# A change to a kernel

A Trainium2 kernel in Tile for eight cores. Each change is traced through the code before it is run; then its result is given, and at the end why.

## The inputs

From the reference program:

~~~python
D_MODEL = 2048
BATCH = 1
SEQ = 256
DEPTH = 2
HEAD_DIM = 128
ROPE_THETA = 10000.0
Q_BLK = 128
NSA_HEADS = 8
NSA_KV_HEADS = 2
NSA_GROUP = NSA_HEADS // NSA_KV_HEADS
CMP_LEN = 32
CMP_STRIDE = 16
SEL_LEN = 64
SEL_TOPK = 16
WIN = 512
SEL_FORCE = 1.0e4
SB_HEADS = 8
DIFF_HEADS = 8
LAMBDA_STD = 0.1
N_EVEN = (DEPTH + 1) // 2
N_ODD = DEPTH // 2
DEEPNORM_ALPHA = (2.0 * DEPTH) ** 0.25
DEEPNORM_BETA = (8.0 * DEPTH) ** -0.25
LN_EPS = 1e-5
RMS_EPS = 1e-5
A_Q = NSA_HEADS * HEAD_DIM
A_KV = NSA_KV_HEADS * HEAD_DIM
A_GATES = 3 * NSA_HEADS
B_W = SB_HEADS * HEAD_DIM
EVEN_SIZES = (A_Q, A_KV, A_KV, A_KV, A_KV, A_KV, A_KV, A_GATES, A_Q, B_W, B_W, B_W, B_W)
EVEN_IN = A_Q + 6 * A_KV + A_GATES + A_Q + 4 * B_W
EVEN_OUT = A_Q + B_W
C_W = DIFF_HEADS * 2 * HEAD_DIM
ODD_SIZES = (C_W, C_W, C_W, C_W)
ODD_IN = 4 * C_W
ODD_OUT = C_W
kernel_name = 'hybrid_nsa_stickbreak_diffattn_deepnorm'
_drawn_inputs = setup_float32
def setup_float32(seed: int = 0) -> dict:
    key = jax.random.key(0)
    k = jax.random.split(key, 24)
    nrm = lambda kk, shape, sc: jax.random.normal(kk, shape, jnp.float32) * sc
    d = HEAD_DIM
    return {
        'x': nrm(k[0], (BATCH, SEQ, D_MODEL), 1.0),
        'ev_w_in': nrm(k[1], (N_EVEN, D_MODEL, EVEN_IN), D_MODEL ** -0.5),
        'ev_pe_k': nrm(k[2], (N_EVEN, CMP_LEN, d), 0.1),
        'ev_pe_v': nrm(k[3], (N_EVEN, CMP_LEN, d), 0.1),
        'ev_w1_k': nrm(k[4], (N_EVEN, CMP_LEN * d, d), (CMP_LEN * d) ** -0.5),
        'ev_w2_k': nrm(k[5], (N_EVEN, d, d), d ** -0.5),
        'ev_w1_v': nrm(k[6], (N_EVEN, CMP_LEN * d, d), (CMP_LEN * d) ** -0.5),
        'ev_w2_v': nrm(k[7], (N_EVEN, d, d), d ** -0.5),
        'ev_w_out': nrm(k[8], (N_EVEN, EVEN_OUT, D_MODEL), EVEN_OUT ** -0.5 * DEEPNORM_BETA),
        'ev_ln_g': 1.0 + nrm(k[9], (N_EVEN, D_MODEL), 0.02),
        'ev_ln_b': nrm(k[10], (N_EVEN, D_MODEL), 0.02),
        'od_w_in': nrm(k[11], (N_ODD, D_MODEL, ODD_IN), D_MODEL ** -0.5),
        'od_lq1': nrm(k[12], (N_ODD, d), LAMBDA_STD),
        'od_lk1': nrm(k[13], (N_ODD, d), LAMBDA_STD),
        'od_lq2': nrm(k[14], (N_ODD, d), LAMBDA_STD),
        'od_lk2': nrm(k[15], (N_ODD, d), LAMBDA_STD),
        'od_gn_g': 1.0 + nrm(k[16], (N_ODD, DIFF_HEADS * 2 * d), 0.02),
        'od_w_out': nrm(k[17], (N_ODD, ODD_OUT, D_MODEL), ODD_OUT ** -0.5 * DEEPNORM_BETA),
        'od_ln_g': 1.0 + nrm(k[18], (N_ODD, D_MODEL), 0.02),
        'od_ln_b': nrm(k[19], (N_ODD, D_MODEL), 0.02),
    }
def setup_float32(seed=0):
    import zlib
    import numpy as np
    out = dict(_drawn_inputs(seed))
    spreads = {}
    factors = {'ev_pe_k': 8.0,
     'ev_pe_v': 8.0,
     'ev_w1_k': 7.295,
     'ev_w2_k': 7.713,
     'ev_ln_g': 2.714,
     'od_lq1': 3.571,
     'od_lk1': 3.935,
     'od_lq2': 5.347,
     'od_lk2': 5.36,
     'od_gn_g': 8.0,
     'od_ln_g': 2.843,
     'od_ln_b': 2.913}
    for name, (base, spread) in spreads.items():
        noise = np.random.default_rng([zlib.crc32(name.encode()), seed]).standard_normal(out[name].shape)
        drawn = base * np.exp(spread * noise) if base else spread * noise
        out[name] = __import__('jax').numpy.asarray(drawn.astype(out[name].dtype))
    for name, factor in factors.items():
        out[name] = (out[name] * factor).astype(out[name].dtype)
    return out
def setup_inputs():
    return {k: jnp.asarray(v).astype(jnp.bfloat16) for k, v in setup_float32(0).items()}
~~~

## The kernel

This version passes the check below. Parts that the changes do not touch are left out, as marked.

~~~python
import math
import numpy as np
import ml_dtypes
from concourse import mybir, bass
import concourse.tile as tile
from concourse.libnrt import PhysicalAddress, get_dma_mask_from_physical, logical_to_physical_core_id
BF = mybir.dt.bfloat16
F32 = mybir.dt.float32
AF = mybir.ActivationFunctionType
ALU = mybir.AluOpType
AX = mybir.AxisListType
GROUPS = [list(range(8))]
CORES = ("core_a", "core_b", "hbm")
ALPHA = (2.0 * 2) ** 0.25
EPS = 1e-5
PE, DVE, ACT, POOL = mybir.EngineType.PE, mybir.EngineType.DVE, mybir.EngineType.Activation, mybir.EngineType.Pool
SCALE = 128 ** -0.5
LAM_INIT = 0.8 - 0.6 * math.exp(-0.3)
NEG = -1.0e30
PARTS = (((0, 4), (4, 8)), ((0, 4), (4, 6), (6, 8)))
def input_shard_spec():
    return {
        "ev_pe_k": (None, CORES, None),
        "ev_pe_v": (None, CORES, None),
        "ev_w1_k": (None, CORES, None),
        "ev_w1_v": (None, CORES, None),
        "ev_w_out": (None, None, CORES),
        "od_w_out": (None, None, CORES),
        "od_gn_g": (None, CORES),
        "od_ln_g": (None, CORES),
        "od_ln_b": (None, CORES),
    }
def _tables():
    t = np.arange(256, dtype=np.float64)
    inv = 10000.0 ** (-np.arange(0, 128, 2) / 128.0)
    ang = t[None, :] * inv[:, None]
    tab = np.stack([np.concatenate([np.cos(ang)] * 2, 0), np.concatenate([np.sin(ang)] * 2, 0)], 1)
    return tab.reshape(128, 512).astype(ml_dtypes.bfloat16)
def kernel(tc, ins, outs):
# ... lines 40 to 42 left out
    def after(inst, *others):
        for o in others:
            tc.add_manual_dep(inst.ins, o.ins.name, mybir.DependencyInfo(mybir.DependencyClass.Sync, mybir.DependencyReason.DATA),
                              reason="load order")
    def behind(inst, *others):
        for o in others:
            tc.add_manual_dep(inst.ins, o.ins.name, mybir.DependencyInfo(mybir.DependencyClass.NoSync, mybir.DependencyReason.SCHED_ONLY),
                              reason="engine order")
        return inst
    with tc.sbuf_pool(name="sb", bufs=1) as sb, tc.psum_pool(name="psum", bufs=8) as psp, \
            tc.sbuf_pool(name="wk", bufs=2) as wk, tc.manual_schedule(engines={PE, DVE, ACT, POOL}):
        def ps(shape=(128, 512), dt=F32):
            return psp.tile(list(shape), dt, name="ps", tag="ps")
        xn = sb.tile([128, 2, 2048], BF, name="xn", tag="xnw")
# ... lines 57 to 61 left out
        def C(name):
            return consts[name][:]
        def fill(name, cols, value):
            consts[name] = sb.tile([128, cols], BF, name="c_" + name)
            nc.gpsimd.memset(consts[name][:], value)
            return consts[name]
        def select(dst, src, pattern, op, value, base, mult):
            nc.gpsimd.affine_select(dst, src, pattern, op, value, base=base, channel_multiplier=mult)
        ones = fill("ones", 128, 1.0)
        small = sb.tile([128, 128], BF, name="small")
# ... lines 72 to 74 left out
        cs = sb.tile([128, 2, 256], BF, name="cs")
# ... lines 76 to 79 left out
        w_kv = sb.tile([128, 16, 256], BF, name="w_kv", tag="wkv")
        for h in range(4):
            nc.sync.dma_start(out=w_kv[:, 4 * h:4 * h + 4], in_=evw[:, 4 * h:4 * h + 4, bass.ds(pid * 195 + 1024, 256)])
        w_T = sb.tile([128, 2, 16, 256], BF, name="w_T", tag="w_T")
        w_N = sb.tile([128, 16, 256], BF, name="w_N", tag="w_N")
        pair, odd = pid // 2, pid % 2
        def block(base):
            return pair * 256 + odd * (base[1] - base[0]) + base[0]
        def load_T(s, base, h):
            return nc.sync.dma_start(out=w_T[:, s, 8 * h:8 * h + 8], in_=evw[:, 8 * h:8 * h + 8, bass.ds(block(base), 256)])
        def load_N(h):
            return nc.sync.dma_start(out=w_N[:, 8 * h:8 * h + 8, :], in_=evw[:, 8 * h:8 * h + 8, bass.ds(block((5656, 2584)), 256)])
# ... lines 92 to 101 left out
        w1 = sb.tile([128, 2, 4, 128], BF, name="w1")
        w2 = sb.tile([128, 2, 128], BF, name="w2")
        xo = sb.tile([128, 2, 256], BF, name="xo")
        lq = sb.tile([4, 128], BF, name="lq")
        g2b = sb.tile([128, 2, 256], BF, name="g2b")
        wo1 = sb.tile([128, 16, 256], BF, name="wo1", tag="wkv")
        w_o = sb.tile([128, 4, 16, 256], BF, name="w_o")
        wo2 = sb.tile([128, 16, 256], BF, name="wo2", tag="xnw")
        odw = ins["od_w_in"][0].rearrange("(k p) c -> p k c", p=128)
        def loads(gate, *which):
            for d in which:
                after(d(), gate)
        def ld(out, in_):
            return lambda: nc.sync.dma_start(out=out, in_=in_)
# ... lines 116 to 125 left out
        kv_mine = sb.tile([128, 2, 195], BF, name="kv_mine")
        kv_all = sb.tile([128, 2, 8, 195], BF, name="kv_all")
        h_mine = sb.tile([128, 60], F32, name="h_mine")
        h_all = sb.tile([128, 8, 60], F32, name="h_all")
        ob_T = sb.tile([128, 256], BF, name="ob_T")
        ob_all = sb.tile([128, 8, 256], BF, name="ob_all")
        oa_T = sb.tile([128, 256], BF, name="oa_T")
        oa_all = sb.tile([128, 8, 256], BF, name="oa_all")
        gz = sb.tile([128, 2, 256], BF, name="gz")
        gz_all = sb.tile([128, 8, 2, 258], BF, name="gz_all")
        st_mine = sb.tile([1, 512], F32, name="st_mine")
        st_all = sb.tile([8, 512], F32, name="st_all")
        o1_T = sb.tile([128, 2, 2, 128], BF, name="o1_T")
        o1_all0 = sb.tile([128, 2, 8, 128], BF, name="o1_all0")
        o1_all1 = sb.tile([128, 2, 8, 128], BF, name="o1_all1")
        bs_mine = sb.tile([128, 2, 6], F32, name="bs_mine")
        bs_all = sb.tile([128, 2, 8, 6], F32, name="bs_all")
        f_mine = sb.tile([128, 2, 256], BF, name="f_mine")
        f_all = sb.tile([128, 2, 8, 256], BF, name="f_all")
        nc.vector.memset(f_all[:], 0.0)
        RX = [sb.tile([128, 2, 256], BF, name="rx%d" % i) for i in range(3)]
        EX = [sb.tile([128, 2, 256], BF, name="ex%d" % i) for i in range(3)]
        with tc.collective(replica_groups=GROUPS, sems=21,
# ... lines 149 to 163 left out
            identf = sb.tile([128, 128], F32, name="identf")
# ... lines 165 to 167 left out
            mhalf = sb.tile([128, 2], F32, name="mhalf")
            nc.gpsimd.memset(mhalf[:], -0.5)
            gbr = sb.tile([128, 2, 256], BF, name="gbr")
            gbc = sb.tile([128, 2, 2, 128], BF, name="gbc")
            nc.gpsimd.memset(gbc[:], 0.0)
            R = sb.tile([128, 256], BF, name="R")
            epsc = sb.tile([128, 1], F32, name="epsc")
            nc.gpsimd.memset(epsc[:], EPS)
            def gather(dst, src, pat):
                sem = sems.pop(0)
                inc = cc.remote_dma_broadcast_einops(dst[:], src[:], remote_sem=sem, repeat=pat)
                cc.wait_inc(sem, inc, acquire=[dst[:]])
            def swap(i):
                sem = sems.pop(0)
                for arm in tc.SwitchCoreId([mybir.EngineType.Pool], n=512):
                    r = arm.logical % 8
                    phys = [logical_to_physical_core_id(arm.logical - r + q, arm.node_id_4, trn_type="TRN2") for q in (r, r ^ 1)]
                    tr = []
                    for q, p, lanes in ((r, phys[0], 0x00ff), (r ^ 1, phys[1], 0xff00)):
                        to = PhysicalAddress.from_phys(p)
                        tr.append(bass.RemoteDMATransfer(
                            dma_engine_mask=get_dma_mask_from_physical(phys[0], p) & lanes, srcs=[RX[i][:, q % 2, :]],
                            dsts=[bass.Dst(EX[i][:, r % 2, :], rid=to.rid, pnc=to.pnc, write_sem=sem.sem)],
                            alu_op=bass.HOSTGEN_ALU_COPY))
                    cc.remote_dma_fused(tr)
                cc.wait_inc(sem, 16, acquire=[EX[i][:]], expected_ns=1500)
# ... lines 194 to 208 left out
            prow = [None, None]
            def rows(s, lo, hi, n=48):
                if lo == 0:
                    prow[s] = ps((128, 2, 48))
                for k in range(lo, hi):
                    for h in range(2):
                        first = k == 0 and h == 0
                        out = prow[s][:].rearrange("p h c -> p (h c)") if first else prow[s][:, h, 0:n]
                        nc.tensor.matmul(out, w_o[:, s, k, 128 * h:128 * h + 128], gbm[:, k, 0:96 if first else n], start=first, stop=(k == 15 and h == 1))
            def rows_split(s):
                c = prow[s][:, :, 0:2]
                nc.vector.tensor_copy(gbc[:, s, :, 0:128:64], c)
                nc.vector.tensor_tensor(gbc[:, s, :, 32:128:64], c, gbc[:, s, :, 0:128:64], ALU.subtract)
            def rows_out(s):
                p = ps((128, 2, 128), BF)
                for h in range(2):
                    nc.tensor.transpose(p[:, h, :], gbc[:, s, h, :], C("ident"))
                nc.vector.tensor_copy(gbr[:, s, :], p[:].rearrange("p h f -> p (h f)"))
            def warm(n, cols=256):
                p = ps()
                for _ in range(n):
                    nc.tensor.matmul(p[:, 0:128], C("ones"), C("ones"), start=True, stop=True)
            warm(20)
            xT = sb.tile([128, 16, 256], BF, name="xT", tag="xT")
# ... lines 233 to 250 left out
            with tc.manual_schedule(engines={PE, DVE, ACT, POOL}):
                kvh = nc.vector.snap(pid // 4)
                def halfT(s, p, h, js=(0, 1)):
                    for j in js:
                        for k in range(8 * h, 8 * h + 8):
                            nc.tensor.matmul(p[j][:], w_T[:, s, k, j * 128:(j + 1) * 128], xT[:, k, :], start=(k == 0), stop=(k == 15))
                def halfN(p, h, t, lo=0, hi=8):
                    for k in range(8 * h + lo, 8 * h + hi):
                        nc.tensor.matmul(p[t][:], xT[:, k, t * 128:(t + 1) * 128], w_N[:, k, :], start=(k == 0), stop=(k == 15))
                def masked(p, parts, mask, last=True):
                    for i, ((lo, hi), a, b) in enumerate(parts):
                        nc.tensor.matmul(p[:, lo:hi], a, b, start=(i == 0), stop=False)
                    nc.tensor.matmul(p[:].rearrange("p (b f) -> p b f", f=128)[:, 0:3:2, :], C("ident"),
                                     C(mask).rearrange("p (b f) -> p b f", f=128), start=False, stop=last)
                def scores(p, qT, kT):
                    masked(p, [((0, 128), qT[:, 0:128], kT[:, 0:128]), ((128, 384), qT[:, 128:256], kT[:, 0:256])], "mN")
                def neg_max(p):
                    nm = wk.tile([128, 2], F32, name="nm", bufs=8)
                    nc.vector.tensor_reduce(nm[:, 0:1], p[:, 0:128], AX.X, ALU.max, negate=True)
                    nc.vector.tensor_reduce(nm[:, 1:2], p[:, 128:384], AX.X, ALU.max, negate=True)
                    nc.vector.tensor_scalar(nm[:], nm[:], SCALE, None, ALU.mult)
                    return nm
                def probs(p, nm, sums):
                    pn = wk.tile([128, 384], F32, name="pn", bufs=2)
                    for t, (lo, hi) in enumerate(((0, 128), (128, 384))):
                        nc.scalar.activation(pn[:, lo:hi], p[:, lo:hi], AF.Exp, bias=nm[:, t:t + 1], scale=SCALE, accum_out=sums[t])
                    return pn
                def transposed(pn):
                    p = ps((128, 384), BF)
                    for b in range(3):
                        nc.tensor.transpose(p[:, 128 * b:128 * b + 128], pn[:, 128 * b:128 * b + 128], C("ident"))
                    return p
                p0 = [ps((128, 256)) for _ in range(2)]
                for h in range(2):
                    halfT(0, p0, h)
                nc.vector.tensor_copy(RX[0][:, 0, :], p0[0][:])
                done = nc.scalar.copy(RX[0][:, 1, :], p0[1][:])
                swap(0)
                loads(done, lambda: load_N(0))
                qaT, kbT, qbT, gbt = EX[0][:, 0, :], EX[0][:, 1, :], EX[1][:, 0, :], EX[1][:, 1, :]
                p1 = [ps((128, 256)) for _ in range(2)]
                halfT(1, p1, 0)
                kso = sb.tile([128, 2, 2, 128], BF, name="kso")
                vso = sb.tile([128, 2, 2, 128], BF, name="vso")
                kvf = kv_all[:].rearrange("p t r f -> p t (r f)")
                kv6 = kvf[:, :, 0:1536].rearrange("p t (s f) -> p t s f", f=256)
                for t in range(2):
                    done = nc.vector.tensor_copy(kso[:, t], kv6[:, t, 2:6:2, bass.ds(kvh * 128, 128)])
                loads(done, *ld_w1, *ld_w2)
                gg = sb.tile([128, 2, 3], F32, name="gg")
                gw = sb.tile([128, 2, 3], F32, name="gw")
                nc.vector.tensor_copy(gw[:], kvf[:, :, bass.ds(pid * 3 + 1536, 3)])
                nc.vector.tensor_scalar(gw[:], gw[:], -80.0, None, ALU.max)
                nc.scalar.activation(gw[:], gw[:], AF.Exp, scale=-1.0)
                nc.scalar.activation(gw[:], gw[:], AF.Ln, bias=1.0)
                nc.scalar.activation(gg[:], gw[:], AF.Exp, scale=-1.0)
                nc.gpsimd.tensor_scalar(gg[:], gg[:], 0.5, None, ALU.mult)
                halfT(1, p1, 1, (0,))
                nc.vector.tensor_copy(RX[1][:, 0, :], p1[0][:])
# ... lines 310 to 320 left out
                kraw = sb.tile([128, 2, 256], BF, name="kraw")
                nc.scalar.copy(kraw[:], pkk[:])
                kvT = [sb.tile([128, 2, 272], BF, name="kvT%d" % v) for v in range(2)]
                nc.vector.tensor_copy(kvT[1][:, :, 0:256], pk[1][:])
                nc.scalar.copy(kvT[0][:, :, 0:256], pk[0][:])
                smT = sb.tile([128, 48], F32, name="smT")
                nc.vector.tensor_copy(smT[:, 0:42], psm[:, 0:42])
                X = sb.tile([128, 4, 15, 4], BF, name="X")
                for v in (1, 0):
                    nc.vector.tensor_tensor(
                        X[:, 2 * v:2 * v + 2],
                        kvT[v][:, :, bass.ds(pid * 4, 240)].rearrange("p b (n l) -> p b n l", l=16)[:, :, :, 0:4],
                        smT[:, 34 + 4 * v:38 + 4 * v].unsqueeze(1).unsqueeze(1).to_broadcast([128, 2, 15, 4]), ALU.add)
                for t in range(2):
                    nc.vector.tensor_copy(vso[:, t], kv6[:, t, 3:6:2, bass.ds(kvh * 128, 128)])
                t1 = wk.tile([128, 256], F32, name="t1", tag="tmp", bufs=8)
                nc.vector.tensor_tensor(t1[:], qaT[:], C("cos"), ALU.mult)
                u1 = wk.tile([128, 2, 256], F32, name="u1", bufs=1)
                nc.gpsimd.tensor_tensor(u1[:, 0], kraw[:, 0], C("cos"), ALU.mult)
                nc.gpsimd.tensor_tensor(u1[:, 1], kraw[:, 1], C("cos"), ALU.mult)
                halfT(1, p1, 1, (1,))
                done = nc.scalar.copy(RX[1][:, 1, :], p1[1][:])
                swap(1)
                loads(done, lambda: load_N(1))
                t2 = wk.tile([128, 256], F32, name="t2", tag="tmp", bufs=8)
                u2 = wk.tile([128, 2, 256], F32, name="u2", bufs=1)
                qr = sb.tile([128, 256], BF, name="qr")
                kr = sb.tile([128, 2, 256], BF, name="kr")
# ... lines 349 to 351 left out
                pN = [ps((128, 256)) for _ in range(2)]
                ph, psS, pz, psW = ps((128, 60)), ps((128, 384)), ps((128, 384)), ps((128, 384))
                nc.vector.tensor_tensor(u2[:, 0], pkr[:, 0], C("sin"), ALU.mult)
                nc.vector.tensor_tensor(t2[:], pr[:], C("sin"), ALU.mult)
                nc.vector.tensor_tensor(kr[:, 0], u1[:, 0], u2[:, 0], ALU.add)
                nc.vector.tensor_tensor(qr[:], t1[:], t2[:], ALU.add)
                halfN(pN, 0, 0)
                for v in range(2):
# ... lines 360 to 363 left out
                nc.vector.tensor_tensor(u2[:, 1], pkr[:, 1], C("sin"), ALU.mult)
                gather(h_all, h_mine, "R p f -> S p R f")
                gbm = sb.tile([128, 16, 96], BF, name="gbm", tag="w_T")
                nc.gpsimd.memset(gbm[:], 0.0)
                for c in range(2):
                    nc.gpsimd.tensor_copy(gbm[:, :, c], smT[:, 16 * c:16 * c + 16])
                masked(pz, [((0, 256), kbT[:, 0:128], qbT[:, 0:256]), ((256, 384), kbT[:, 128:256], qbT[:, 128:256])], "mSB")
                halfN(pN, 0, 1, 0, 2)
                scores(psS, qr, kr[:, 0])
                nc.vector.tensor_tensor(kr[:, 1], u1[:, 1], u2[:, 1], ALU.add)
                halfN(pN, 0, 1, 2, 8)
                scores(psW, qr, kr[:, 1])
                halfN(pN, 1, 0)
                halfN(pN, 1, 1)
                zc = sb.tile([128, 384], F32, name="zc")
                zm = sb.tile([128, 384], F32, name="zm")
                sp = sb.tile([128, 384], F32, name="sp")
                sph = sb.tile([128, 384], BF, name="sph")
                spl = sb.tile([128, 384], BF, name="spl")
                den = sb.tile([128, 3, 2], F32, name="den")
                nc.scalar.copy(zm[:], pz[:])
                done = nc.vector.tensor_scalar(zc[:], zm[:], 80.0 / SCALE, None, ALU.min)
                loads(done, *ld_wo1)
                nmS = neg_max(psS)
                nc.scalar.activation(zc[:], zc[:], AF.Exp, scale=SCALE)
                nc.scalar.activation(sp[:], zc[:], AF.Ln, bias=1.0)
                nc.scalar.preload_act_table_set("exp_and_others")
                nmW = neg_max(psW)
                def weighted(b, pn, shape=None):
                    pw = wk.tile([128, 384], BF, name="pw", bufs=2) if shape is None else shape
                    for t, (lo, hi) in enumerate(((0, 128), (128, 384))):
                        (nc.vector, nc.gpsimd)[t].tensor_scalar(pw[:, lo:hi], pn[:, lo:hi], den[:, b, t:t + 1], gg[:, t, b:b + 1], ALU.mult, ALU.mult)
                    return pw
                hs = sb.tile([128, 2, 15], F32, name="hs")
                hsig = sb.tile([128, 2, 15], F32, name="hsig")
                hT = sb.tile([128, 2, 15], BF, name="hT")
                for v in range(2):
                    nc.vector.tensor_reduce(hs[:, v, :], h_all[:, :, bass.ds(kvh * 15 + 30 * v, 15)].rearrange("p r n -> p n r"), AX.X, ALU.add)
                nc.scalar.activation(hsig[:], hs[:], AF.Exp, scale=-1.0)
                pnS = probs(psS, nmS, [den[:, 1, t:t + 1] for t in range(2)])
                nc.vector.scalar_tensor_tensor(sp[:], sp[:], 1.0 / SCALE, zm[:], ALU.mult, ALU.max)
                nc.vector.tensor_scalar(hsig[:], hsig[:], 1.0e30, 1.0, ALU.min, ALU.add)
                nc.gpsimd.tensor_copy(sph[:], sp[:])
                nc.gpsimd.tensor_tensor(spl[:], sp[:], sph[:], ALU.subtract)
                nc.vector.reciprocal(hsig[:], hsig[:])
                nc.vector.tensor_tensor(hT[:], hsig[:], hs[:], ALU.mult)
                nc.scalar.copy(RX[2][:, :, 0:128], pN[0][:].rearrange("p (h f) -> p h f", h=2))
                done = nc.vector.tensor_copy(RX[2][:, :, 128:256], pN[1][:].rearrange("p (h f) -> p h f", h=2))
                loads(done, *ld_o[0], ld_xo, *ld_lq)
                swap(2)
                pnW = probs(psW, nmW, [den[:, 2, t:t + 1] for t in range(2)])
                pc = ps((128, 512))
                nc.tensor.matmul(pc[:, 0:15], w2[:, 0, :], hT[:, 0, :], start=True, stop=True)
                nc.tensor.matmul(pc[0:15, 128:256], hT[:, 1, :], w2[:, 1, :], start=True, stop=True)
                kcT = sb.tile([128, 15], BF, name="kcT")
                vcn = sb.tile([15, 128], BF, name="vcn")
                nc.vector.reciprocal(den[:, 1, :], den[:, 1, :])
                nc.vector.tensor_copy(kcT[:], pc[:, 0:15])
                pwS = weighted(1, pnS)
                warm(5)
                vb = EX[2][:, 0, :].rearrange("p (t f) -> p t f", t=2)
                gat = EX[2][:, 1, :].rearrange("p (t f) -> p t f", t=2)
                pcs = pc[:, 320:352].rearrange("p (t n) -> p t n", t=2)
                for t in range(2):
                    nc.tensor.matmul(pcs[:, t, 0:15], qaT[:, t * 128:(t + 1) * 128], kcT[:], start=True, stop=False)
                    nc.tensor.matmul(pcs[:, t, 0:15], C("ident"), C("mCN")[:, 15 * t:15 * t + 15], start=False, stop=True)
                nmc = sb.tile([128, 2], F32, name="nmc")
                nc.vector.tensor_reduce(nmc[:], pcs[:, :, 0:15], AX.X, ALU.max, negate=True)
                ptS_ = transposed(pwS)
                nc.vector.tensor_scalar(nmc[:], nmc[:], 1.0e29, SCALE, ALU.min, ALU.mult)
                nc.vector.reciprocal(den[:, 2, :], den[:, 2, :])
                pnc = sb.tile([128, 2, 15], F32, name="pnc")
                pwc = sb.tile([128, 2, 15], BF, name="pwc")
                for t in range(2):
                    nc.scalar.activation(pnc[:, t, :], pcs[:, t, 0:15], AF.Exp, bias=nmc[:, t:t + 1], scale=SCALE, accum_out=den[:, 0, t:t + 1])
                pwW = weighted(2, pnW)
                ptS, ptW = [sb.tile([128, 384], BF, name="pt" + n) for n in "SW"]
                nc.scalar.copy(ptS[:], ptS_[:])
                nc.scalar.copy(vcn[:], pc[0:15, 128:256])
                sgbT = sb.tile([128, 256], F32, name="sgbT")
                pa = ps((128, 384))
                for i, (src, last) in enumerate(((sph, False), (spl, True))):
                    nc.tensor.matmul(pa[:, 0:256], C("tri"), src[:, 0:256], start=(i == 0), stop=False)
                    nc.tensor.matmul(pa[:, 256:384], C("tri"), src[:, 256:384], start=False, stop=False)
                    nc.tensor.matmul(pa[:, 128:256], C("negones"), src[:, 256:384], start=False, stop=last)
                warm(6)
                ptW_ = transposed(pwW)
                pgT = ps((128, 256), BF)
                for t in range(2):
                    nc.tensor.transpose(pgT[:, t * 128:(t + 1) * 128], gat[:, t, :], C("ident"))
                nc.vector.tensor_scalar(den[:, 0, :], den[:, 0, :], 1.0e-30, None, ALU.max)
                nc.vector.reciprocal(den[:, 0, :], den[:, 0, :])
                ta = wk.tile([128, 256], F32, name="sig", tag="sig", bufs=3)
                sga = sb.tile([128, 256], F32, name="sga")
                nc.scalar.activation(ta[:], pgT[:], AF.Tanh, scale=0.5)
                for t in range(2):
                    nc.vector.tensor_scalar(pwc[:, t, :], pnc[:, t, :], den[:, 0, t:t + 1], gg[:, t, 0:1], ALU.mult, ALU.mult)
                nc.vector.tensor_copy(ptW[:], ptW_[:])
                asum = sb.tile([128, 384], F32, name="asum")
                aT = sb.tile([128, 384], BF, name="aT")
                nc.vector.tensor_tensor(asum[:], pa[:], zm[:], ALU.add)
                nc.vector.scalar_tensor_tensor(sga[:], ta[:], 1.0, pgT[:], ALU.add, ALU.mult)
                po, poA = ps((128, 256)), ps((128, 256))
                def branch(b, pt):
                    nc.tensor.matmul(poA[:], vso[:, 0, b, :], pt[:, 0:256], start=(b == 0), stop=False)
                    nc.tensor.matmul(poA[:, 128:256], vso[:, 1, b, :], pt[:, 256:384], start=False, stop=False)
                branch(0, ptS)
                pct = ps((128, 256), BF)
                for t in range(2):
                    nc.tensor.transpose(pct[0:15, t * 128:(t + 1) * 128], pwc[:, t, :], C("ident"))
                pcT = sb.tile([15, 256], BF, name="pcT")
                nc.scalar.copy(pcT[:], pct[0:15, :])
                nc.scalar.activation(aT[:], asum[:], AF.Exp, scale=SCALE)
                nc.scalar.activation(sgbT[:], gbt, AF.Tanh, scale=0.5)
                branch(1, ptW)
                nc.tensor.matmul(poA[:], vcn[:], pcT[:], start=False, stop=True)
                rows(0, 0, 8)
                nc.vector.tensor_tensor(oa_T[:], poA[:], sga[:], ALU.mult)
                gather(oa_all, oa_T, "R p f -> S p R f")
                nc.vector.scalar_tensor_tensor(sgbT[:], sgbT[:], 1.0, gbt, ALU.add, ALU.mult)
                nc.tensor.matmul(po[:, 0:128], vb[:, 0, :], aT[:, 0:128], start=True, stop=True)
                nc.tensor.matmul(po[:, 128:256], vb[:, 0, :], aT[:, 128:256], start=True, stop=False)
                nc.tensor.matmul(po[:, 128:256], vb[:, 1, :], aT[:, 256:384], start=False, stop=True)
                done = nc.vector.scalar_tensor_tensor(ob_T[:], po[:], 0.5, sgbT[:], ALU.mult, ALU.mult)
                gather(ob_all, ob_T, "R p f -> S p R f")
                loads(done, *ld_o[1])
                warm(6)
                rows(0, 8, 16)
                rows_split(0)
                xoT = sb.tile([128, 2, 256], F32, name="xoT")
                p = ps((128, 2, 256), BF)
                for j in range(2):
                    for t in range(2):
                        nc.tensor.transpose(p[:, j, t * 128:(t + 1) * 128], xo[:, t, j * 128:(j + 1) * 128], C("ident"))
                nc.scalar.activation(xoT[:], p[:], AF.Copy, scale=ALPHA)
                lam = sb.tile([128, 4], F32, name="lam")
                lqT = sb.tile([128, 4], F32, name="lqT")
                lt = sb.tile([128, 2], F32, name="lt")
                lth = sb.tile([128, 4], BF, name="lth")
                plq = ps((128, 4))
                nc.tensor.matmul(plq[:], lq[:], C("ident")[0:4, 0:4], start=True, stop=True)
                nc.vector.tensor_copy(lqT[:], plq[:])
                warm(2)
                xog = sb.tile([128, 2, 256], F32, name="xog")
                gown = sb.tile([128, 2, 2], F32, name="gown")
                gal = sb.tile([128, 2, 2], F32, name="gal")
                gnT = sb.tile([128, 2], F32, name="gnT")
                for c in range(2):
                    nc.gpsimd.tensor_copy(gz_all[:, :, :, 256 + c], smT[:, 16 * c:16 * c + 16].rearrange("p (r j) -> p r j", j=2))
                    nc.gpsimd.tensor_copy(gown[:, c, :], smT[:, bass.ds(pid * 2 + 16 * c, 2)])
                nc.gpsimd.tensor_scalar(gal[:], gown[:], ALPHA, None, ALU.mult)
                nc.gpsimd.tensor_tensor(lt[:], lqT[:, 0:2], lqT[:, 2:4], ALU.mult)
                nc.gpsimd.tensor_copy(lth[:, 0:2], lt[:])
                nc.gpsimd.tensor_tensor(lth[:, 2:4], lt[:], lth[:, 0:2], ALU.subtract)
                nc.gpsimd.tensor_scalar(gnT[:], smT[:, 32:34], 0.5 * (1.0 - LAM_INIT), None, ALU.mult)
                for j in range(2):
                    nc.scalar.activation(xog[:, j, :], xoT[:, j, :], AF.Copy, scale=gown[:, 0, j:j + 1])
                nc.scalar.preload_act_table_set("natural_log_exp_and_others")
            z32 = sb.tile([128, 2, 256], F32, name="z32")
            zsq = sb.tile([128, 2, 2, 256], BF, name="zsq")
# ... lines 524 to 527 left out
            for j in range(2):
                p = pj[j]
                for k in range(8):
                    nc.tensor.matmul(p[:], wo1[:, 8 + k, j * 128:(j + 1) * 128], ob_all[:, k, :], start=False, stop=(k == 7))
                nc.vector.scalar_tensor_tensor(gz[:, j, :], p[:], gown[:, 0, j:j + 1], xog[:, j, :], ALU.mult, ALU.add)
                nc.vector.tensor_tensor(z32[:, j, :], p[:], xoT[:, j, :], ALU.add)
                gather(gz_all[:, :, j, 0:256], gz[:, j, :], "R p f -> S p R f")
                nc.scalar.copy(zsq[:, j, 0, :], z32[:, j, :])
                nc.scalar.activation(zsq[:, j, 1, :], z32[:, j, :], AF.Square)
            pst = ps((128, 512))
            def stat(j):
                nc.tensor.matmul(pst[0:1, :], C("ones")[:, 0:1], zsq[:, j].rearrange("p m f -> p (m f)"), start=(j == 0), stop=(j == 1))
# ... lines 540 to 542 left out
            for i in range(2):
                nc.tensor.matmul(plam[:], C("ones"), lth[:, 2 * i:2 * i + 2], start=(i == 0), stop=(i == 1))
            warm(1)
            stat(0)
            rows(1, 8, 16, 24)
            rows_split(1)
            nc.scalar.activation(lam[:, 0:2], plam[:], AF.Exp)
            nc.gpsimd.tensor_tensor(lam[:, 2:3], lam[:, 1:2], lam[:, 0:1], ALU.subtract)
            nc.gpsimd.tensor_scalar(lam[:, 2:3], lam[:, 2:3], LAM_INIT, None, ALU.subtract)
            late = sb.tile([128, 4096], BF, name="late", tag="xT")
            qk = late[:, 0:1024].rearrange("p (a f) -> p a f", a=4)
# ... lines 554 to 556 left out
            with tc.manual_schedule(engines={PE, DVE, ACT, POOL}):
                def mm(p, a, j, lo=0, hi=8):
                    cols = 256 if a < 4 else 258
                    for r in range(lo, hi):
                        nc.tensor.matmul(p[:, 0:cols], w_o[:, a // 2, 2 * r + j, (a % 2) * 128:(a % 2) * 128 + 128], gz_all[:, r, j, 0:cols],
                                         start=(j == 0 and r == 0), stop=(a >= 4 and j == 1 and r == 7))
                def rank(p, a):
                    nc.tensor.matmul(p[:], gbr[:, a // 2, (a % 2) * 128:(a % 2) * 128 + 128], R[:], start=False, stop=True)
                def norm(p, lo=0, hi=256, gb=None):
                    if gb is None:
                        gb = wk.tile([128, 2], F32, name="gb", tag="gb", bufs=4)
                        nc.vector.tensor_copy(gb[:], p[:, 256:258])
                    B = wk.tile([128, hi - lo], F32, name="B", tag="tmp", bufs=8)
                    nc.vector.tensor_tensor(B[:], p[:, lo:hi], rstd[:, lo:hi], ALU.mult)
                    nc.vector.scalar_tensor_tensor(B[:], nmr[:, lo:hi], gb[:, 0:1], B[:], ALU.mult, ALU.add)
                    return B, gb
                def rope_in(p):
                    raw = wk.tile([128, 256], BF, name="raw", tag="raw", bufs=4)
                    nc.scalar.copy(raw[:], p[:])
                    return raw
                def rope_c(raw, eng):
                    B = wk.tile([128, 256], F32, name="rc", tag="tmp", bufs=8)
                    eng.tensor_tensor(B[:], raw[:], cosr[:], ALU.mult)
                    return B
                def rope_mm(raw):
                    p = ps((128, 256))
                    nc.tensor.matmul(p[:], C("perm"), raw[:], start=True, stop=True)
                    return p
                def rope_out(a, B, p):
                    r2 = wk.tile([128, 256], F32, name="r2", tag="tmp", bufs=8)
                    nc.vector.tensor_tensor(r2[:], p[:], sinr[:], ALU.mult)
                    nc.vector.tensor_tensor(qk[:, a, :], B[:], r2[:], ALU.add)
                pq0, pk0 = ps((128, 256)), ps((128, 256))
                mm(pq0, 0, 0, 0, 2)
# ... lines 591 to 595 left out
                sth = sb.tile([8, 512], BF, name="sth")
                stl = sb.tile([8, 512], BF, name="stl")
# ... lines 598 to 606 left out
                stats = sb.tile([128, 8, 256], F32, name="stats", tag="w_N")
# ... lines 608 to 642 left out
                dn = sb.tile([128, 2, 2], F32, name="dn")
                psc = [None, None]
                def soft_mm(a):
                    psc[a] = ps((128, 384))
                    scores(psc[a], qk[:, a], qk[:, 2 + a])
                def soft(a):
                    nm = wk.tile([128, 2], F32, name="nm", bufs=8)
                    pn = wk.tile([128, 384], F32, name="pn", bufs=2)
                    part = (0, 128), (128, 384)
                    for t, (lo, hi) in enumerate(part):
                        nc.vector.tensor_reduce(nm[:, t:t + 1], psc[a][:, lo:hi], AX.X, ALU.max, negate=True)
                    for t, (lo, hi) in enumerate(part):
                        nc.scalar.activation(pn[:, lo:hi], psc[a][:, lo:hi], AF.Exp, bias=nm[:, t:t + 1], accum_out=dn[:, a, t:t + 1])
                    return pn
# ... lines 657 to 663 left out
                es = sb.tile([128, 2], F32, name="es")
# ... lines 665 to 671 left out
                def value(B, gb):
                    v = wk.tile([128, 256], BF, name="vT", tag="raw", bufs=4)
                    nc.scalar.activation(v[:], B[:], AF.Identity, bias=gb[:, 1:2])
                    vT.append(v)
# ... lines 676 to 682 left out
                for j in range(2):
                    nc.gpsimd.tensor_tensor(z32[:, j, :], z32[:, j, :], rstd[:], ALU.mult)
                    nc.gpsimd.tensor_tensor(z32[:, j, :], z32[:, j, :], nmr[:], ALU.add)
                    nc.gpsimd.tensor_scalar(z32[:, j, :], z32[:, j, :], gal[:, 0, j:j + 1], gal[:, 1, j:j + 1], ALU.mult, ALU.add)
                    nc.gpsimd.tensor_copy(x1h[:, j, :], z32[:, j, :])
                    nc.gpsimd.tensor_tensor(x1l[:, j, :], z32[:, j, :], x1h[:, j, :], ALU.subtract)
                nc.vector.reciprocal(dn[:, 1, :], dn[:, 1, :])
                nc.vector.scalar_tensor_tensor(dn[:, 1, :], dn[:, 1, :], lam[:, 2:3], dn[:, 0, :], ALU.mult, ALU.mult)
                gb5 = wk.tile([128, 2], F32, name="gb", tag="gb", bufs=4)
                nc.scalar.copy(gb5[:], p5[:, 256:258])
                nb5 = wk.tile([128, 256], F32, name="nb", tag="tmp", bufs=8)
                nc.scalar.activation(nb5[:], nmr[:], AF.Identity, scale=gb5[:, 0:1], bias=gb5[:, 1:2])
                pd = wk.tile([128, 384], BF, name="pw", bufs=2)
                for t, (lo, hi) in enumerate(((0, 128), (128, 384))):
                    nc.vector.scalar_tensor_tensor(pd[:, lo:hi], pn1[:, lo:hi], dn[:, 1, t:t + 1], pn0[:, lo:hi], ALU.mult, ALU.add)
                ptd_ = transposed(pd)
                ptd = sb.tile([128, 384], BF, name="ptd")
                mm(p6, 6, 0, 3, 8)
                B5 = wk.tile([128, 256], F32, name="B", tag="tmp", bufs=8)
                v5 = wk.tile([128, 256], BF, name="vT", tag="raw", bufs=4)
                nc.vector.tensor_tensor(B5[:], p5[:, 0:256], rstd[:], ALU.mult)
                nc.vector.tensor_copy(ptd[:], ptd_[:])
                nc.vector.tensor_tensor(v5[:], B5[:], nb5[:], ALU.add)
                vT.append(v5)
                for i in range(2):
                    for t in range(2):
                        nc.tensor.transpose(pv[i][:, t, :], vT[i][:, t * 128:(t + 1) * 128], C("ident"))
                    mm(p6, 6, 1, 2 * i, 3 * i + 2)
                nc.scalar.copy(v1[:, :, 0:128], pv[0][:])
                nc.vector.tensor_copy(v1[:, :, 128:256], pv[1][:])
                pos = [ps((128, 256)) for _ in range(2)]
# ... lines 714 to 721 left out
                ss = sb.tile([128, 2], F32, name="ss")
                for t in range(2):
                    sq = wk.tile([128, 256], F32, name="sq", tag="tmp", bufs=8)
                    nc.scalar.activation(sq[:], pos[t][:], AF.Square, scale=1.0 / 16, accum_out=ss[:, t:t + 1])
                nc.gpsimd.tensor_tensor(ss[:], ss[:], es[:], ALU.add)
                nc.gpsimd.tensor_tensor(ss[:], ss[:], mhalf[:], ALU.pow)
                th = wk.tile([128, 256], F32, name="th", tag="sig", bufs=3)
                th1 = [wk.tile([128, 128], F32, name="th1", tag="sig", bufs=3) for _ in range(2)]
                gt = [gt0, gt1]
                ogT = sb.tile([128, 256], F32, name="ogT")
                mm(p7, 7, 0, 0, 7)
                og0 = wk.tile([128, 256], F32, name="og0", tag="tmp", bufs=8)
                nc.scalar.activation(og0[:], poT[0][:], AF.Copy, scale=gnT[:, 0:1])
                gb = wk.tile([128, 2], F32, name="gb", tag="gb", bufs=4)
                half = sb.tile([128, 2], F32, name="half")
                B = wk.tile([128, 256], F32, name="B", tag="tmp", bufs=8)
                nc.vector.tensor_copy(gb[:], p6[:, 256:258])
                nc.vector.tensor_tensor(B[:], p6[:, 0:256], rstd[:], ALU.mult)
                nc.vector.tensor_scalar(half[:, 0:1], gb[:, 1:2], 0.5, None, ALU.mult)
                nc.vector.scalar_tensor_tensor(B[:], nmr[:], gb[:, 0:1], B[:], ALU.mult, ALU.add)
                nc.scalar.activation(th[:], B[:], AF.Tanh, scale=0.5, bias=half[:, 0:1])
                nc.vector.scalar_tensor_tensor(gt[0][:], B[:], gb[:, 1:2], og0[:], ALU.add, ALU.mult)
                nc.vector.scalar_tensor_tensor(gt[0][:], th[:], 1.0, gt[0][:], ALU.add, ALU.mult)
                nc.scalar.activation(ogT[:], poT[1][:], AF.Copy, scale=gnT[:, 1:2])
                pss = ps((128, 256))
                for t in range(2):
# ... lines 748 to 754 left out
                gb = wk.tile([128, 2], F32, name="gb", tag="gb", bufs=4)
                nc.vector.tensor_copy(gb[:], p7[:, 256:258])
                B1 = [wk.tile([128, 128], F32, name="B1", tag="tmp", bufs=8) for _ in range(2)]
                halves = [slice(0, 128), slice(128, 256)]
                for t, h in enumerate(halves):
                    nc.vector.tensor_tensor(B1[t][:], p7[:, h], rstd[:, h], ALU.mult)
                    if t == 0:
                        nc.vector.tensor_scalar(half[:, 1:2], gb[:, 1:2], 0.5, None, ALU.mult)
                for t, h in enumerate(halves):
                    nc.vector.scalar_tensor_tensor(B1[t][:], nmr[:, h], gb[:, 0:1], B1[t][:], ALU.mult, ALU.add)
                    nc.scalar.activation(th1[t][:], B1[t][:], AF.Tanh, scale=0.5, bias=half[:, 1:2])
                nc.scalar.preload_act_table_set("sqrt_and_friends")
                for t, h in enumerate(halves):
                    nc.vector.scalar_tensor_tensor(gt[1][:, h], B1[t][:], gb[:, 1:2], ogT[:, h], ALU.add, ALU.mult)
                    nc.vector.scalar_tensor_tensor(o1_T[:, 1, t, :], th1[t][:], 1.0, gt[1][:, h], ALU.add, ALU.mult)
                    gather(o1_all1[:, t], o1_T[:, 1, t], "R p f -> S p R f")
                po2 = [ps((128, 256)) for _ in range(2)]
# ... lines 772 to 774 left out
            mv = sb.tile([128, 2, 2], F32, name="mv")
            std = sb.tile([128, 2], F32, name="std")
            zg = sb.tile([128, 2, 256], F32, name="zg")
            with tc.manual_schedule(engines={mybir.EngineType.PE, mybir.EngineType.DVE}):
                def out1(t, j, lo=0, hi=8):
                    for r in range(lo, hi):
                        nc.tensor.matmul(po2[t][:], o1_all1[:, t, r, :] if j else o1_all0[:, t, r, :], wo2[:, 2 * r + j, :], start=False, stop=(j == 1 and r == 7))
                def stats1(t):
                    nc.vector.bn_stats(bs_mine[:, t, :], po2[t][:])
                    gather(bs_all[:, t], bs_mine[:, t], "R p f -> S p R f")
                def aggregate1(t):
                    nc.vector.bn_aggr(mv[:, t, :], bs_all[:, t].rearrange("p r s -> p (r s)"))
                    nc.scalar.activation(std[:, t:t + 1], mv[:, t, 1:2], AF.Sqrt, bias=epsc[:])
                def center1(t):
                    nc.vector.scalar_tensor_tensor(zg[:, t, :], po2[t][:], mv[:, t, 0:1], g2b[:, 0, :], ALU.subtract, ALU.mult)
                def final1(t):
                    i = nc.vector.reciprocal(std[:, t:t + 1], std[:, t:t + 1])
                    nc.vector.scalar_tensor_tensor(f_mine[:, t, :], zg[:, t, :], std[:, t:t + 1], g2b[:, 1, :], ALU.mult, ALU.add)
                    to_rank0(t)
                    return i
                warm(2)
                out1(0, 0)
                out1(1, 0)
                out1(0, 1)
                out1(1, 1)
                stats1(0)
                aggregate1(0)
                center1(0)
                stats1(1)
                final1(0)
                aggregate1(1)
                center1(1)
                sent = final1(1)
        oo = outs[0][0].rearrange("(t p) c -> p t c", p=128)
        for t in range(2):
            for a, b in PARTS[t]:
                after(nc.sync.dma_start(out=oo[:, t, 256 * a:256 * b], in_=f_all[:, t, a:b].rearrange("p r f -> p (r f)")), sent)
~~~

## The check

Each version is built for the chip and then run in the instruction-level simulator with its race detector on. The run must end, and the outputs must be finite and agree with the reference within bounds. A version can fail by a data race, a semaphore race, a deadlock, NaN or inf, wrong values, a read of memory that it has not written, or a refusal by the build. The simulator fills memory that was never written with NaN and refuses most reads of bytes that still belong to an earlier tile. Tile gives a tile its slot at its first write; tiles of one tag take their slots in the order in which the code first writes them, while other ready work may be reordered; a deadlock over slots is found when the kernel is built.

## Change 1, to the kernel above

~~~diff
--- before.py
+++ after.py
@@ -381,27 +381,32 @@
                 sph = sb.tile([128, 384], BF, name="sph")
                 spl = sb.tile([128, 384], BF, name="spl")
                 den = sb.tile([128, 3, 2], F32, name="den")
-                nc.scalar.copy(zm[:], pz[:])
-                done = nc.vector.tensor_scalar(zc[:], zm[:], 80.0 / SCALE, None, ALU.min)
+                nc.scalar.activation(zm[:], pz[:], AF.Copy, scale=SCALE)
+                done = nc.vector.tensor_scalar(zc[:], zm[:], 80.0, None, ALU.min)
                 loads(done, *ld_wo1)
                 nmS = neg_max(psS)
-                nc.scalar.activation(zc[:], zc[:], AF.Exp, scale=SCALE)
+                nc.scalar.activation(zc[:], zc[:], AF.Exp)
                 nc.scalar.activation(sp[:], zc[:], AF.Ln, bias=1.0)
-                nc.scalar.preload_act_table_set("exp_and_others")
                 nmW = neg_max(psW)
+                nc.vector.tensor_tensor(sp[:], sp[:], zm[:], ALU.max)
                 def weighted(b, pn, shape=None):
                     pw = wk.tile([128, 384], BF, name="pw", bufs=2) if shape is None else shape
                     for t, (lo, hi) in enumerate(((0, 128), (128, 384))):
-                        (nc.vector, nc.gpsimd)[t].tensor_scalar(pw[:, lo:hi], pn[:, lo:hi], den[:, b, t:t + 1], gg[:, t, b:b + 1], ALU.mult, ALU.mult)
+                        (nc.gpsimd if b == 1 and t == 1 else nc.vector).tensor_scalar(pw[:, lo:hi], pn[:, lo:hi], den[:, b, t:t + 1], gg[:, t, b:b + 1], ALU.mult, ALU.mult)
                     return pw
                 hs = sb.tile([128, 2, 15], F32, name="hs")
                 hsig = sb.tile([128, 2, 15], F32, name="hsig")
                 hT = sb.tile([128, 2, 15], BF, name="hT")
-                for v in range(2):
-                    nc.vector.tensor_reduce(hs[:, v, :], h_all[:, :, bass.ds(kvh * 15 + 30 * v, 15)].rearrange("p r n -> p n r"), AX.X, ALU.add)
+                pnS = probs(psS, nmS, [den[:, 1, t:t + 1] for t in range(2)])
+                h4 = sb.tile([128, 4, 2, 15], F32, name="h4")
+                hv = h_all[:].rearrange("p r (v x) -> p r v x", v=2)
+                nc.gpsimd.tensor_tensor(h4[:], hv[:, 0:4, :, bass.ds(kvh * 15, 15)], hv[:, 4:8, :, bass.ds(kvh * 15, 15)], ALU.add)
+                nc.gpsimd.tensor_tensor(h4[:, 0:2], h4[:, 0:2], h4[:, 2:4], ALU.add)
+                nc.gpsimd.tensor_tensor(hs[:], h4[:, 0], h4[:, 1], ALU.add)
                 nc.scalar.activation(hsig[:], hs[:], AF.Exp, scale=-1.0)
-                pnS = probs(psS, nmS, [den[:, 1, t:t + 1] for t in range(2)])
-                nc.vector.scalar_tensor_tensor(sp[:], sp[:], 1.0 / SCALE, zm[:], ALU.mult, ALU.max)
+                pnW = probs(psW, nmW, [den[:, 2, t:t + 1] for t in range(2)])
+                nc.vector.reciprocal(den[:, 1, :], den[:, 1, :])
+                pwS = weighted(1, pnS)
                 nc.vector.tensor_scalar(hsig[:], hsig[:], 1.0e30, 1.0, ALU.min, ALU.add)
                 nc.gpsimd.tensor_copy(sph[:], sp[:])
                 nc.gpsimd.tensor_tensor(spl[:], sp[:], sph[:], ALU.subtract)
@@ -411,16 +416,16 @@
                 done = nc.vector.tensor_copy(RX[2][:, :, 128:256], pN[1][:].rearrange("p (h f) -> p h f", h=2))
                 loads(done, *ld_o[0], ld_xo, *ld_lq)
                 swap(2)
-                pnW = probs(psW, nmW, [den[:, 2, t:t + 1] for t in range(2)])
                 pc = ps((128, 512))
                 nc.tensor.matmul(pc[:, 0:15], w2[:, 0, :], hT[:, 0, :], start=True, stop=True)
                 nc.tensor.matmul(pc[0:15, 128:256], hT[:, 1, :], w2[:, 1, :], start=True, stop=True)
+                ptS_ = transposed(pwS)
                 kcT = sb.tile([128, 15], BF, name="kcT")
                 vcn = sb.tile([15, 128], BF, name="vcn")
-                nc.vector.reciprocal(den[:, 1, :], den[:, 1, :])
                 nc.vector.tensor_copy(kcT[:], pc[:, 0:15])
-                pwS = weighted(1, pnS)
-                warm(5)
+                nc.vector.reciprocal(den[:, 2, :], den[:, 2, :])
+                ptS, ptW = [sb.tile([128, 384], BF, name="pt" + n) for n in "SW"]
+                nc.scalar.copy(ptS[:], ptS_[:])
                 vb = EX[2][:, 0, :].rearrange("p (t f) -> p t f", t=2)
                 gat = EX[2][:, 1, :].rearrange("p (t f) -> p t f", t=2)
                 pcs = pc[:, 320:352].rearrange("p (t n) -> p t n", t=2)
@@ -429,17 +434,14 @@
                     nc.tensor.matmul(pcs[:, t, 0:15], C("ident"), C("mCN")[:, 15 * t:15 * t + 15], start=False, stop=True)
                 nmc = sb.tile([128, 2], F32, name="nmc")
                 nc.vector.tensor_reduce(nmc[:], pcs[:, :, 0:15], AX.X, ALU.max, negate=True)
-                ptS_ = transposed(pwS)
                 nc.vector.tensor_scalar(nmc[:], nmc[:], 1.0e29, SCALE, ALU.min, ALU.mult)
-                nc.vector.reciprocal(den[:, 2, :], den[:, 2, :])
+                pwW = weighted(2, pnW)
                 pnc = sb.tile([128, 2, 15], F32, name="pnc")
                 pwc = sb.tile([128, 2, 15], BF, name="pwc")
                 for t in range(2):
                     nc.scalar.activation(pnc[:, t, :], pcs[:, t, 0:15], AF.Exp, bias=nmc[:, t:t + 1], scale=SCALE, accum_out=den[:, 0, t:t + 1])
-                pwW = weighted(2, pnW)
-                ptS, ptW = [sb.tile([128, 384], BF, name="pt" + n) for n in "SW"]
-                nc.scalar.copy(ptS[:], ptS_[:])
                 nc.scalar.copy(vcn[:], pc[0:15, 128:256])
+                nc.scalar.preload_act_table_set("exp_and_others")
                 sgbT = sb.tile([128, 256], F32, name="sgbT")
                 pa = ps((128, 384))
                 for i, (src, last) in enumerate(((sph, False), (spl, True))):
@@ -472,8 +474,8 @@
                 for t in range(2):
                     nc.tensor.transpose(pct[0:15, t * 128:(t + 1) * 128], pwc[:, t, :], C("ident"))
                 pcT = sb.tile([15, 256], BF, name="pcT")
-                nc.scalar.copy(pcT[:], pct[0:15, :])
-                nc.scalar.activation(aT[:], asum[:], AF.Exp, scale=SCALE)
+                nc.vector.tensor_copy(pcT[:], pct[0:15, :])
+                nc.scalar.activation(aT[:], asum[:], AF.Exp)
                 nc.scalar.activation(sgbT[:], gbt, AF.Tanh, scale=0.5)
                 branch(1, ptW)
                 nc.tensor.matmul(poA[:], vcn[:], pcT[:], start=False, stop=True)
@@ -798,9 +800,9 @@
                 out1(0, 1)
                 out1(1, 1)
                 stats1(0)
+                stats1(1)
                 aggregate1(0)
                 center1(0)
-                stats1(1)
                 final1(0)
                 aggregate1(1)
                 center1(1)
~~~

### Trace

1. The hunks in the diff's order, without judgement.
 - Hunk 1a: `zm` becomes SCALE·z, read from PSUM tile `pz`. The clamp becomes 80.0, and Exp runs without a scale.
 - Hunk 1b: the max into `sp` becomes a plain `tensor_tensor`, and it moves up.
 - Hunk 1c: `weighted` uses Pool only for b=1, t=1. `probs` for S and W, the `den` reciprocals and `weighted` calls move.
 - Hunk 1d: the `h_all` sum goes from two DVE reductions to three Pool adds, through the new tile `h4`.
 - Hunks 2 and 3: `transposed(pwS)` and the `ptS` copy move up, `warm(5)` goes, and the table preload moves down.
 - Hunk 4: `pcT` is copied by DVE, and `aT` uses Exp without a scale.
 - Hunk 5: `stats1(1)` precedes `aggregate1(0)`.

2. Does the rescaling hold?
 - Before: sp' = max(ln(1+exp(SCALE·min(z, 80/SCALE)))/SCALE, z), then exp(SCALE·(pa+z)).
 - After: sp = SCALE·sp', `zm` = SCALE·z, and `pa` is linear in `sph` and `spl`. So `asum` is SCALE times the old one and exp needs no scale.
 - A large negative mask entry stays large and negative: if it is NEG, it becomes -8.8e28. Its clamp does nothing, exp gives 0, Ln gives 0, max gives 0, and `aT` gives 0.
 - Every reader of `zm` printed (clamp, max, asum) is converted. `AF.Copy` with a scale is the documented affine form. The values agree up to bf16 rounding of `sph`/`spl`.

3. Are the moved soft-plus lines ordered? ACT writes `sp` with Ln. DVE takes the max in place, element on element. Then `nc.gpsimd.tensor_copy(sph[:], sp[:])` reads it. Tile puts waits on each of these two edges, and no engine meets its consumer before its producer in program order.

4. Pool tags.
 - `pn` has two slots: `pnS` takes one, `pnW` the other. Neither waits for the other's release.
 - `pw` has two slots, for `pwS` and `pwW`.
 - The later `pn0`/`pn1` are written long after both are read. No slot wait points forward.

5. PSUM slots, 8 of tag `ps`.
 - First writes near here: pN0, ph, pz, pN1, psS, psW, then `pc`, `ptS_`, `pa`.
 - `pz` is released by `zm`, `psS` by the reduction and `probs`, `psW` likewise, and `pN` by the RX[2] copies. All of these stand before `pc` in the code.
 - `warm(5)` took one slot, so demand falls. `ptS_` is released by `nc.scalar.copy(ptS[:], ptS_[:])`, which stands before `pa`. No cycle appears.

6. Engine order around the moved block, by hand.
 - ACT: Exp, Ln, probs S, hsig Exp (needs `hs` from Pool), probs W, RX copy, ptS copy.
 - Pool: h4 adds (need the `h_all` gather), pwS upper part (needs `den[:,1]` from DVE), sph, spl, the swap.
 - DVE: neg_max W, max, reciprocal of `den[:,1]` (needs probs S), pwS lower part, hsig clamp, hT, RX copy.
 - Probs S is ahead of the hsig Exp on ACT, and Pool's adds need only the gather, so these waits close no loop. Probs W waits behind hsig, but the den[:,1] reciprocal needs only probs S.

7. Is the new sum the same sum?
 - `h_all` is [128, 8, 60]; splitting 60 as (v x), v=2, gives x=30. Element v, kvh·15+n sits at 30v + 15·kvh + n, as in the old `bass.ds(kvh * 15 + 30 * v, 15)`.
 - kvh is 0 or 1, so the last index is 29, inside x.
 - Ranks 0..3 plus 4..7 fill `h4[:, 0:4]`. Then rows 0:2 += 2:4, then 0 + 1. All eight ranks are counted once.
 - Shapes are [128,4,2,15], [128,2,2,15] and [128,2,15]. Memory is SBUF only, so Pool may touch it. Every element of `h4` read is written first.
 - Could consecutive Pool adds read stale data? The Trainium skill's GPSIMD page says core k serves its own 16 partitions. These adds never leave a partition, and Tile orders the tile accesses.

8. Who computes the index on Pool?
 - The definition is `kvh = nc.vector.snap(pid // 4)`. It puts the quotient in a register of the Vector engine.
 - Its printed users so far are `nc.vector.tensor_copy(kso...)`, `nc.vector.tensor_copy(vso...)` and the old `nc.vector.tensor_reduce(hs...)`: all Vector.
 - The first new add is `nc.gpsimd.tensor_tensor(h4[:], hv[:, 0:4, :, bass.ds(kvh * 15, 15)], ...)`. Its address must come from a register on Pool.
 - The architecture page of the Trainium skill says that each engine has its own instruction stream, sequencer and program counter. A value snapped through `nc.vector` is a per-engine value.
 - The other Pool lines with a run-time offset use `pid` itself: `smT[:, bass.ds(pid * 2 + 16 * c, 2)]` on `nc.gpsimd`. No printed line snaps `kvh` for Pool, and the diff adds none.
 - So Pool is given an operand whose register exists on DVE only. The instruction cannot be lowered as written.

9. The remaining places.
 - `pcT` on DVE has one PSUM input and bf16 SBUF output, which is legal. It precedes `oa_T`, which needs it through PE, so the order is right.
 - `weighted(2, ...)` on DVE reads SBUF with fp32 scalars. `den[:,2]` is inverted first.
 - The preload now follows the `pnc` exps. The ScalarE page's set `natural_log_exp_and_others` holds exp as well as ln, and Tanh comes after the preload.
 - `vcn` is still copied before its matmul.

10. The tail. Semaphores pop in the order stats 0, stats 1, final 0 both before and after, since `aggregate1` and `center1` pop none. `to_rank0` is partly left out. Each gather writes its own t-part of `bs_all` with its own semaphore, and `aggregate1(0)` reads only t=0.

11. Weighing. Arithmetic, slots, engine order and the tail all close. One fault stands: the Vector-snapped `kvh` as an offset in a Pool instruction. It would be met while the instruction is built, before any simulation. The doubt is whether the value carries its `pid // 4` expression along, so that Pool could recompute it; then nothing else printed would stop the version. The forecast is a refusal by the build.

Verdict before the run: the build refuses it (chance of passing: 40 in 100).

### Result

The version passed the check.

## Why change 1 passed

A near version was refused by the build:

~~~text
AssertionError: tensor_tensor on nc.gpsimd: max with in0 dt.float32, in1 dt.float32 and out dt.float32 has no Pool-engine datapath: with a floating-point out the Pool engine runs only pow, or add, subtract and mult on floating-point inputs (neuron-cc: NCC_IBIR766 "the Pool engine only supports pow/add/subtract/mult for float TensorTensor", or NCC_IXCG966 / NCC_IXCG083 when in0 is a 32- or 64-bit integer); use nc.vector.tensor_tensor
~~~

From that version to this one:

~~~diff
--- before.py
+++ after.py
@@ -389,4 +389,5 @@
                 nc.scalar.activation(sp[:], zc[:], AF.Ln, bias=1.0)
                 nmW = neg_max(psW)
+                nc.vector.tensor_tensor(sp[:], sp[:], zm[:], ALU.max)
                 def weighted(b, pn, shape=None):
                     pw = wk.tile([128, 384], BF, name="pw", bufs=2) if shape is None else shape
@@ -397,8 +398,10 @@
                 hsig = sb.tile([128, 2, 15], F32, name="hsig")
                 hT = sb.tile([128, 2, 15], BF, name="hT")
-                nc.gpsimd.tensor_tensor(sp[:], sp[:], zm[:], ALU.max)
                 pnS = probs(psS, nmS, [den[:, 1, t:t + 1] for t in range(2)])
-                for v in range(2):
-                    nc.vector.tensor_reduce(hs[:, v, :], h_all[:, :, bass.ds(kvh * 15 + 30 * v, 15)].rearrange("p r n -> p n r"), AX.X, ALU.add)
+                h4 = sb.tile([128, 4, 2, 15], F32, name="h4")
+                hv = h_all[:].rearrange("p r (v x) -> p r v x", v=2)
+                nc.gpsimd.tensor_tensor(h4[:], hv[:, 0:4, :, bass.ds(kvh * 15, 15)], hv[:, 4:8, :, bass.ds(kvh * 15, 15)], ALU.add)
+                nc.gpsimd.tensor_tensor(h4[:, 0:2], h4[:, 0:2], h4[:, 2:4], ALU.add)
+                nc.gpsimd.tensor_tensor(hs[:], h4[:, 0], h4[:, 1], ALU.add)
                 nc.scalar.activation(hsig[:], hs[:], AF.Exp, scale=-1.0)
                 pnW = probs(psW, nmW, [den[:, 2, t:t + 1] for t in range(2)])
~~~

The place where it could most easily have broken is the soft-plus maximum. The passing version has `nc.vector.tensor_tensor(sp[:], sp[:], zm[:], ALU.max)`. The near version had the same operands and `ALU.max` under `nc.gpsimd`, and the build refused it: with a floating-point out, Pool runs only pow, or add, subtract and mult on floating-point inputs.

That rule comes from the message. The GPSIMD page only ranks Pool behind VectorE for elementwise max, as about 2× slower; the message goes further and allows no such float `tensor_tensor`.

The three new Pool adds stay inside the rule: `h4`, `hs` and `h_all` are F32 and the op is `ALU.add`. `spl` is a subtract, and the scaled copies in `weighted` are `tensor_scalar`, which the message does not cover.

The offset `bass.ds(kvh * 15, 15)` in `nc.gpsimd.tensor_tensor(h4[:], ...)` was accepted, although `kvh` comes from `nc.vector.snap(pid // 4)`. No printed line shows how Pool obtains that value. The simulated pass does not settle the chip.

The values agree because `zm`, the clamp and `sp` are all scaled by SCALE, and both later Exp calls drop their scale.

The trace in hindsight. Step 8 went wrong: "So Pool is given an operand whose register exists on DVE only. The instruction cannot be lowered as written." It took the engine named in the `snap` call as a limit on where the resulting value may be used. The architecture page says that engines have separate streams; it does not say that the tool refuses an index expression across engines. The printed code holds `pid // 4` and Pool offsets built on `pid`, so step 11's own doubt, that Pool could get the value from the expression, deserved more weight than the refusal. The run shows acceptance, not the mechanism.

Step 3 noted that DVE takes the max but checked only ordering, so the one risk that the near version shows was never tested. Step 7 checked memory, shapes and initialisation of the Pool adds, but not whether Pool has `ALU.add` on F32. The recounted figures, such as the last index 29 and -8.8e28, stand.

To carry over. When float `tensor_tensor` work is moved to Pool, check each op against the Pool list of pow, add, subtract and mult. Do not call a refusal from a `snap` on another engine alone when no printed rule forbids using the value there.
